# A change to a kernel

A Trainium2 kernel in Tile. Each change is traced through the code before it is run; then its result is given, and at the end why.

## The inputs

From the reference program:

~~~python
D_MODEL = 1024
BATCH = 1
SEQ = 256
DEPTH = 2
HEAD_DIM = 64
N_HEADS_A = 8
N_KV_A = 2
HPG_A = N_HEADS_A // N_KV_A
N_HEADS_B = 8
N_HEADS = N_HEADS_A + N_HEADS_B
WIDTH_A = N_HEADS_A * HEAD_DIM
WIDTH_B = N_HEADS_B * HEAD_DIM
MIX_WIDTH = WIDTH_A + WIDTH_B
KV_A = N_KV_A * HEAD_DIM
IN_SPLITS = (WIDTH_A, KV_A, KV_A, KV_A, KV_A, KV_A, KV_A, N_HEADS_A * 3, WIDTH_B, WIDTH_B, WIDTH_B)
IN_WIDTH = sum(IN_SPLITS)
CMP_LEN = 32
CMP_STRIDE = 16
CMP_HIDDEN = 256
SEL_BLOCK = 64
SEL_TOPK = 16
WIN_A = 512
NSA_QBLOCK = 64
DIL_PAIRS = ((128, 1), (512, 4), (2048, 16))
N_BUCKETS = 32
MAX_DISTANCE = 2048
D_FF = 2816
N_EXPERTS = 8
TOP_K = 2
D_FF_EXPERT = 3584
MOE_CHUNK = 256
RMS_EPS = 1e-6
NEG = -1e30
SCALE = HEAD_DIM ** -0.5
kernel_name = 'hymba_nsa_dilated_moe_trunk'
_drawn_inputs = setup_inputs
def setup_inputs(seed: int = 0) -> dict:
    key = jax.random.key(seed)
    k = jax.random.split(key, 24)
    n_dense = (DEPTH + 1) // 2
    n_moe = DEPTH // 2
    def nrm(kk, shape, scale):
        return jax.random.normal(kk, shape, jnp.float32) * scale
    def gain(kk, shape):
        return 1.0 + 0.02 * jax.random.normal(kk, shape, jnp.float32)
    return {
        'x': nrm(k[0], (BATCH, SEQ, D_MODEL), 1.0),
        'rel_bias': nrm(k[1], (N_BUCKETS, N_HEADS), 0.5),
        'attn_norm': gain(k[2], (DEPTH, D_MODEL)),
        'w_in': nrm(k[3], (DEPTH, D_MODEL, IN_WIDTH), D_MODEL ** -0.5),
        'nsa_q_norm': gain(k[4], (DEPTH, HEAD_DIM)),
        'nsa_k_norm': gain(k[5], (DEPTH, 3, HEAD_DIM)),
        'cmp_pos': nrm(k[6], (DEPTH, 2, CMP_LEN, HEAD_DIM), 0.1),
        'cmp_w1': nrm(k[7], (DEPTH, 2, CMP_LEN * HEAD_DIM, CMP_HIDDEN), (CMP_LEN * HEAD_DIM) ** -0.5),
        'cmp_b1': nrm(k[8], (DEPTH, 2, CMP_HIDDEN), 0.01),
        'cmp_w2': nrm(k[9], (DEPTH, 2, CMP_HIDDEN, HEAD_DIM), CMP_HIDDEN ** -0.5),
        'dil_q_norm': gain(k[10], (DEPTH, HEAD_DIM)),
        'dil_k_norm': gain(k[11], (DEPTH, HEAD_DIM)),
        'out_norm': gain(k[12], (DEPTH, MIX_WIDTH)),
        'w_out': nrm(k[13], (DEPTH, MIX_WIDTH, D_MODEL), MIX_WIDTH ** -0.5),
        'ffn_norm': gain(k[14], (DEPTH, D_MODEL)),
        'ffn_w_gate': nrm(k[15], (n_dense, D_MODEL, D_FF), D_MODEL ** -0.5),
        'ffn_w_up': nrm(k[16], (n_dense, D_MODEL, D_FF), D_MODEL ** -0.5),
        'ffn_w_down': nrm(k[17], (n_dense, D_FF, D_MODEL), D_FF ** -0.5),
        'router_w': nrm(k[18], (n_moe, D_MODEL, N_EXPERTS), D_MODEL ** -0.5),
        'exp_w_gate': nrm(k[19], (n_moe, N_EXPERTS, D_MODEL, D_FF_EXPERT), D_MODEL ** -0.5),
        'exp_w_up': nrm(k[20], (n_moe, N_EXPERTS, D_MODEL, D_FF_EXPERT), D_MODEL ** -0.5),
        'exp_w_down': nrm(k[21], (n_moe, N_EXPERTS, D_FF_EXPERT, D_MODEL), D_FF_EXPERT ** -0.5),
    }
def setup_inputs(seed=0):
    import zlib
    import numpy as np
    out = dict(_drawn_inputs(seed))
    spreads = {}
    factors = {'nsa_k_norm': 3.559, 'cmp_b1': 3.361, 'dil_q_norm': 2.712, 'dil_k_norm': 3.335}
    for name, (base, spread) in spreads.items():
        noise = np.random.default_rng([zlib.crc32(name.encode()), seed]).standard_normal(out[name].shape)
        drawn = base * np.exp(spread * noise) if base else spread * noise
        out[name] = jnp.asarray(drawn.astype(out[name].dtype))
    for name, factor in factors.items():
        out[name] = (out[name] * factor).astype(out[name].dtype)
    return out
~~~

## The kernel

This version passes the check below. Parts that the changes do not touch are left out, as marked.

~~~python
import math
from contextlib import ExitStack
import numpy as np
import concourse.bass as bass
import concourse.tile as tile
from concourse import mybir
from concourse._compat import with_exitstack
F32 = mybir.dt.float32
F32R = mybir.dt.float32r
BF16 = mybir.dt.bfloat16
I32 = mybir.dt.int32
U32 = mybir.dt.uint32
AF = mybir.ActivationFunctionType
ALU = mybir.AluOpType
AX = mybir.AxisListType
PSUM = bass.MemoryType.PSUM
DRAM = bass.MemoryType.DRAM
S = 256
NT = 2
D = 1024
KD = 8
# ... lines 22 to 25 left out
NE = 8
FE = 3584
EPS = 1e-6
# ... lines 29 to 32 left out
C_ID, C_TRI, C_IOTA, C_BDM, C_VALID, C_END = 0, 128, 256, 386, 394, 396
R_AN, R_FN, R_ON, R_POS, R_B1, R_END = 0, 16, 32, 48, 112, 120
# ... lines 35 to 41 left out
N_HI, N_LO = 4, 3
class Weights:
# ... lines 44 to 47 left out
        self.raw = {}
# ... lines 49 to 55 left out
                t = self.raw_pool.tile([128, 2048], F32, name="raw", tag=self.spare[self.loaded])
            else:
                t = self.raw_pool.tile([128, 2048], F32, name="raw", tag="raw", bufs=self.n_raw)
# ... lines 59 to 61 left out
    def take_raw(self, i):
        self.load(i + 1)
        _, nk, w = self.specs[i]
        return self.raw.pop(i)[:, :nk * w].rearrange("p (k w) -> p k w", w=w)
    def next_raw(self):
        while self.used in self.plain:
            self.used += 1
        raw = self.take_raw(self.used)
        _, nk, w = self.specs[self.used]
# ... lines 71 to 75 left out
    def take(self):
        raw, nk, w = self.next_raw()
        out = []
        step = max(1, 1024 // w // 2 * 2)
# ... lines 80 to 93 left out
    def hi(self):
        ws = self.ws
        if ws.used < len(ws.specs):
            raw, nk, w = ws.next_raw()
            src = raw.rearrange("p k w -> p (k w)")
            hi = self.pool.tile([128, 2048], F32R, name="whi", tag="ehi", bufs=N_HI)
            ws.nc.scalar.activation(hi, src, AF.Copy)
            self.his.append((src, hi, nk, w))
    def lo(self):
        if self.his:
            src, hi, nk, w = self.his.pop(0)
            lo = self.pool.tile([128, 2048], F32R, name="wlo", tag="elo", bufs=N_LO)
            self.ws.nc.vector.tensor_tensor(out=lo, in0=src, in1=hi.bitcast(F32), op=ALU.subtract)
            self.full.append([(hi[:, i * w:(i + 1) * w], lo[:, i * w:(i + 1) * w]) for i in range(nk)])
            self.freed += 1
            self.ws.load(self.freed + self.deep)
# ... lines 110 to 112 left out
def trunk_kernel(ctx: ExitStack, tc: tile.TileContext, T: dict, out: bass.AP):
    nc = tc.nc
    pe, act, dve, pool, sp = nc.tensor, nc.scalar, nc.vector, nc.gpsimd, nc.sync
    const = ctx.enter_context(tc.tile_pool(name="const", bufs=1))
    main = ctx.enter_context(tc.tile_pool(name="main", bufs=1))
    ps = ctx.enter_context(tc.tile_pool(name="ps", bufs=2, space=PSUM))
    dram = ctx.enter_context(tc.tile_pool(name="dram", bufs=1, space=DRAM))
    def bank(tag, bufs, name):
        return ps.tile([128, 512], F32, name=name, tag=tag, bufs=bufs)
    def mm_bank(name):
        return bank("mm", MM, name)
    def tr_bank(name):
        return bank("tr", TR, name)
    def cmp_bank(name):
# ... lines 127 to 139 left out
    MOE_CHUNKS = [(c, 512) for c in range(0, FE, 512)]
    for l in range(L):
        w = T["w_in"][l]
        for c0, cw in A_CHUNKS:
            cols(w, 0, 4, c0, cw)
            cols(w, 4, 4, c0, cw)
        for i, (c0, cw) in enumerate(B_CHUNKS):
# ... lines 147 to 166 left out
        else:
            seq = [(e, c) for e in range(NE) for c in range(len(MOE_CHUNKS))]
            first = len(specs)
            for i in range(len(seq) + 1):
# ... lines 171 to 175 left out
                if i > 0:
                    pe_, pc = seq[i - 1]
# ... lines 178 to 194 left out
    ident = cc[:, C_ID:C_ID + 128]
    tri = cc[:, C_TRI:C_TRI + 128]
    iota = cc[:, C_IOTA:C_IOTA + NE]
    slot = cc[:, C_IOTA + 1:C_IOTA + 129]
# ... lines 199 to 208 left out
    def column(row, n=1):
        first = R_FN if row >= R_FN else R_AN
        return vectors[first][:, row - first:row - first + n]
    def gain(row, l, k):
        return column(row + l * KD + k)
    def late_constants():
        vec1 = const.tile([R_END - R_FN, 128], F32, name="vec1")
        for row, end, v in ((R_FN, R_ON, T["ffn_norm"].rearrange("l (k p) -> (l k) p", p=128)),
                            (R_ON, R_POS, T["out_norm"].rearrange("l (k p) -> (l k) p", p=128)),
                            (R_POS, R_B1, T["cmp_pos"].rearrange("l v (q r) d -> (l v q) (r d)", r=2)),
                            (R_B1, R_END, T["cmp_b1"].rearrange("l v (u p) -> (l v u) p", p=128))):
# ... lines 220 to 231 left out
        wr = const.tile([128, KD, NE], F32, name="wr")
# ... lines 233 to 235 left out
        hg = const.tile([128, 12], F32, name="hg")
# ... lines 237 to 240 left out
    ones = const.tile([128, 128], BF16, name="ones")
    dve.memset(ones, 1.0)
    before = const.tile([128, 128], BF16, name="before")
# ... lines 244 to 255 left out
    def rsqrt(ms, shape, name):
        y = main.tile(shape, F32, name=f"y_{name}", tag="rs_y_" + name, bufs=2)
        w = main.tile(shape, F32, name=f"w_{name}", tag="rs_w_" + name)
        ish = main.tile(shape, I32, name=f"i_{name}", tag="rs_i_" + name)
# ... lines 260 to 262 left out
        for _ in range(3):
# ... lines 264 to 267 left out
    def mean_eps(ss, shape, n, name):
        ms = main.tile(shape, F32, name=f"ms_{name}", tag="rs_m_" + name, bufs=2)
        dve.tensor_scalar(out=ms, in0=ss, scalar1=1.0 / n, scalar2=EPS, op0=ALU.mult, op1=ALU.add)
        return ms
    def row_rstd(src, n, name):
        ss = main.tile([128, NT], F32, name="ss", tag="ss_" + name, bufs=2)
        for t in range(NT):
            junk = main.tile([128, D], BF16, name="junk", tag="junk")
            act.activation(junk[:, :n], src[t], AF.Square, accum_out=ss[:, t:t + 1])
        return rsqrt(mean_eps(ss, [128, NT], n, name), [128, NT], name)
    def split_psum(hi, lo, src, scale=None):
# ... lines 279 to 310 left out
    def residual(c0, cw, y, scale=None):
# ... lines 312 to 318 left out
        hi = main.tile([128, KD, S], F32R, name="uhi", tag="uhi")
        lo = main.tile([128, KD, S], F32R, name="ulo", tag="ulo")
# ... lines 321 to 338 left out
    def attention(l, apool, hi, lo, following):
# ... lines 340 to 351 left out
        def back_to_front(tbl, hd, x0, n, step=1):
            last = tbl.shape[-1] - 1 - x0
            return tbl[:, hd, last:(last - n * step if last >= n * step else None):-step]
        rs = row_rstd(h, D, "h")
# ... lines 356 to 359 left out
        def project(c0, cw, off=0):
# ... lines 361 to 366 left out
        def head_rstd(src, n, name, scale=None):
            ss = apool.tile([128, NT, n], F32, name="hss", tag="hss_" + name)
            for t in range(NT):
# ... lines 370 to 374 left out
                dve.tensor_reduce(out=ss[:, t, :], in_=sq[:, :n * HD].rearrange("p (n d) -> p n d", d=HD),
                                  axis=AX.X, op=ALU.add)
# ... lines 377 to 380 left out
        def norm_heads(dst, pj, c0, name, paired=False):
# ... lines 382 to 414 left out
        def branch(units, t, scores, vpj, tbl, banks):
            J = 128 * (t + 1)
            x0 = 128 * (1 - t)
            nj = t + 1
            def front(u, k):
# ... lines 420 to 423 left out
                for i, (hd, _, _, den) in enumerate(u):
# ... lines 425 to 427 left out
                    act.activation(ns[:, c], ns[:, c], AF.Exp, bias=mn[:, i:i + 1], scale=-1.0,
                                   accum_out=den[:, hd:hd + 1])
# ... lines 430 to 445 left out
            for k, u in enumerate(units):
                _, ns = front(u, k)
# ... lines 448 to 450 left out
        def combine(o, den, t, br):
            r = apool.tile([128, 8], F32, name="rd", tag="rd", bufs=2)
            dve.reciprocal(out=r, in_=den)
            cf = apool.tile([128, 8], F32, name="cf", tag="cf", bufs=2)
            if br == 0 and t == 0:
                dve.scalar_tensor_tensor(out=cf, in0=r, scalar=valid, in1=g3[:, t, :, br],
                                         op0=ALU.mult, op1=ALU.mult)
            else:
                dve.tensor_tensor(out=cf, in0=r, in1=g3[:, t, :, br], op=ALU.mult)
            dst = oa[:, t, :]
            if br != 1:
                dst = main.tile([128, 512], F32, name="part", tag="junk")
            dve.tensor_tensor(out=dst.rearrange("p (i d) -> p i d", d=HD), in0=o.rearrange("p (i d) -> p i d", d=HD),
                              in1=cf.unsqueeze(2).to_broadcast([128, 8, HD]), op=ALU.mult)
            if br != 1:
                dve.tensor_tensor(out=oa[:, t, :], in0=oa[:, t, :], in1=dst, op=ALU.add)
# ... lines 467 to 473 left out
        def compress(kv):
            b = cmp_bank("xt").rearrange("p (i t) -> p i t", i=4)
            for i in range(4):
                pe.transpose(b[:, i, :], kv[:, i].rearrange("p r d -> p (r d)"), ident)
            for v in range(2):
                for g in range(2):
                    x = b[:, 2 * v + g, 0:120].rearrange("p (n q) -> p q n", q=8)
                    pos = column(R_POS + l * 32 + v * 16, 16)
                    for half in range(2):
                        x = b[:, 2 * v + g, half * 8:half * 8 + 120].rearrange("p (n q) -> p q n", q=8)
                        dve.tensor_tensor(out=xp[v][:, half * 8:(half + 1) * 8, g, 0:NCMP], in0=x,
                                          in1=pos[:, half * 8:(half + 1) * 8].unsqueeze(2).to_broadcast([128, 8, NCMP]),
                                          op=ALU.add)
            hb = cmp_bank("hid")
# ... lines 488 to 498 left out
            b2 = cmp_bank("hidT")
            pe.transpose(b2[:, 0:128], hs, ident)
            gelu = apool.tile([128, 4, 4, 32], F32, name="gelu", tag="xp0")
            x, y, th, ge = [gelu[:, i] for i in range(4)]
            b1 = column(R_B1 + l * 4, 4)
            dve.tensor_tensor(out=x, in0=b2[:, 0:128].rearrange("p (i n) -> p i n", n=32),
                              in1=b1.unsqueeze(2).to_broadcast([128, 4, 32]), op=ALU.add)
            dve.tensor_tensor(out=y, in0=x, in1=x, op=ALU.mult)
            dve.tensor_scalar(out=y, in0=y, scalar1=0.044715, scalar2=1.0, op0=ALU.mult, op1=ALU.add)
            dve.tensor_tensor(out=y, in0=y, in1=x, op=ALU.mult)
            act.activation(th, y, AF.Tanh, scale=GELU_C)
            dve.scalar_tensor_tensor(out=ge, in0=th, scalar=1.0, in1=x, op0=ALU.add, op1=ALU.mult)
            gr = apool.tile([128, 2, 2, 4, 16], F32, name="gr")
            for u in range(2):
                dve.tensor_copy(gr[:, u], ge[:, 2 + u].rearrange("p (g n) -> p g n", g=2).unsqueeze(2)
                                .to_broadcast([128, 2, 4, 16]))
            b3 = cmp_bank("kvc")
# ... lines 516 to 523 left out
            dve.tensor_tensor(out=bd, in0=b3[:, 64:64 + HD].unsqueeze(1).to_broadcast([128, 8, HD]),
                              in1=bdm.unsqueeze(2).to_broadcast([128, 8, HD]), op=ALU.mult)
            sq = apool.tile([32, HD], F32, name="ksq")
            ss = apool.tile([32, 1], F32, name="kss")
            act.activation(sq, kc[:, 0, :], AF.Square, accum_out=ss)
            r = rsqrt(mean_eps(ss, [32, 1], HD, "kc"), [32, 1], "kc")
            dve.tensor_scalar(out=kc[:, 1, :], in0=kc[:, 0, :], scalar1=r, scalar2=None, op0=ALU.mult)
            dve.tensor_copy(kc[:, 0, :], kc[:, 1, :])
            b4 = cmp_bank("kcT")
            pe.transpose(b4[:, 0:32], kc.rearrange("p r d -> p (r d)"), ident[:32, :32])
            kct = apool.tile([128, 2, 16], F32, name="kct")
            dve.memset(kct, 0.0)
            for g in range(2):
                p = slice(g * 64, g * 64 + 64)
                act.activation(kct[p, g, :], b4[p, g * 16:g * 16 + 16], AF.Copy, scale=hg[p, 2 + l * 3:3 + l * 3])
            return bd, kct
        def compressed(t, qh, ql, kct, bd):
            b = tr_bank("cs")[:, 0:128].rearrange("p (i g n) -> p i g n", g=2, n=16)
# ... lines 542 to 546 left out
            x0 = 31 + 128 * (1 - t)
            for g in range(2):
                c = slice(g * 4, g * 4 + 4)
                dve.tensor_tensor(out=cs[:, c, :], in0=b[:, :, g, 0:NCMP],
                                  in1=back_to_front(ta[g], slice(0, 4), x0, NCMP, 16), op=ALU.add)
            mn = apool.tile([128, 8], F32, name="cmn", tag="cmn")
            dve.tensor_reduce(out=mn, in_=cs, axis=AX.X, op=ALU.min)
            dve.tensor_tensor(out=cs, in0=cs, in1=mn.unsqueeze(2).to_broadcast([128, 8, NCMP]), op=ALU.subtract)
            act.activation(cp[t][:, :, 0:NCMP], cs, AF.Exp, scale=-1.0)
            den = apool.tile([128, 8], F32, name="cden", tag="cden")
            dve.tensor_reduce(out=den, in_=cp[t][:, :, 0:NCMP], axis=AX.X, op=ALU.add)
            b = tr_bank("cpT")
            pe.transpose(b[:, 0:128], cp[t].rearrange("p i n -> p (i n)"), ident)
# ... lines 560 to 564 left out
        def group_a(dq):
            q = main.tile([128, 2, 4, S], F32R, name="qta", tag="x2")
# ... lines 567 to 571 left out
            heads_t((kh[:, 0:1], kl[:, 0:1]), pa, 256, 1, hg[:, 3 + l * 3:4 + l * 3])
            heads_t((kh[:, 1:2], kl[:, 1:2]), pa, 512, 1, hg[:, 4 + l * 3:5 + l * 3])
# ... lines 574 to 576 left out
            act.activation(e3, pa[:, :, 768:792], AF.Exp, scale=-1.0)
            dve.tensor_scalar(out=e3, in0=e3, scalar1=1.0, scalar2=None, op0=ALU.add)
            dve.reciprocal(out=g3.rearrange("p t i b -> p t (i b)"), in_=e3)
            for t in range(NT):
                J = 128 * (t + 1)
                o = [acc_bank(f"o{br}") for br in range(2)]
                den = [apool.tile([128, 8], F32, name=f"den{br}", tag="den", bufs=4) for br in range(2)]
                def scores(b, u):
                    for i in range(0, len(u), 2):
                        g, qi = divmod(u[i][0], 4)
                        p = slice(g * 64, g * 64 + 64)
                        c = slice(t * 128, (t + 1) * 128)
# ... lines 589 to 600 left out
        def group_b(ob):
            qkt = main.tile([128, 8, S], F32, name="qktb", tag="x4")
            qt, kt = qkt[:, 0:4], qkt[:, 4:8]
            heads_t(kt, pb, 512, 4, hg[:, 10 + l:11 + l])
            heads_t(qt, pb, 0, 4, qg[:, 8 + l:9 + l])
            for t in range(NT):
# ... lines 607 to 609 left out
                den = apool.tile([128, 8], F32, name="den", tag="den", bufs=4)
                def scores(b, u):
                    for i, (hd, _, _, _) in enumerate(u):
                        qi, r = divmod(hd, 2)
                        p = slice(r * 64, r * 64 + 64)
# ... lines 615 to 619 left out
                rd = apool.tile([128, 8], F32, name="rd", tag="rd", bufs=2)
                dve.reciprocal(out=rd, in_=den)
                dve.tensor_tensor(out=ob[:, t, :].rearrange("p (i d) -> p i d", d=HD),
                                  in0=o.rearrange("p (i d) -> p i d", d=HD),
                                  in1=rd.unsqueeze(2).to_broadcast([128, 8, HD]), op=ALU.mult)
        def w_out(oh, ol, scale, banks, after=None):
            for c in range(2):
                w = ws.take()
                for g0, cw in column_groups(c, after is not None):
                    y = out_banks(banks[c], cw)
                    g = slice(g0, g0 + cw)
                    for t in range(NT):
                        s = slice(t * 128, (t + 1) * 128)
# ... lines 633 to 635 left out
                    if after is not None:
                        after(c * 512 + g0, cw)
# ... lines 638 to 644 left out
        po = main.tile([128, 8, S], F32R, name="po", tag="uhi")
        transpose_split([oa[:, t, :] for t in range(NT)], R_ON, l, po[:, 0:4], po[:, 4:8], range(4))
        ra = row_rstd([oa[:, t, :] for t in range(NT)], 512, "oa")
        ob = apool.tile([128, NT, 512], F32, name="ob", tag="o")
        group_b(ob)
        pob = main.tile([128, 8, S], F32R, name="pob", tag="x4")
        transpose_split([ob[:, t, :] for t in range(NT)], R_ON, l, pob[:, 0:4], pob[:, 4:8], range(4, 8))
        w_out(po[:, 0:4], po[:, 4:8], ra, (mm_bank, mm_bank))
        rb = row_rstd([ob[:, t, :] for t in range(NT)], 512, "ob")
        nxt, after = following()
        w_out(pob[:, 0:4], pob[:, 4:8], rb, (mm_bank, acc_bank), after)
        return nxt
    def ffn(l, hi, lo):
        rs = row_rstd(h, D, "h")
        th, tl = [[main.tile([128, 8, S], F32R, name=name, tag=f"x{x0 + i}") for i in range(3)]
                  for name, x0 in (("th", 1), ("tl", 4))]
        def turn(c0, cw, hc):
            for f in range(0, cw // 128, 2):
                b = tr_bank("fT")
                for j in range(2):
                    for t in range(NT):
                        pe.transpose(b[:, j * S + t * 128:j * S + (t + 1) * 128],
                                     hc[:, t, (f + j) * 128:(f + j + 1) * 128], ident)
                i, k = divmod(c0 // 128 + f, 8)
                split_psum(th[i][:, k:k + 2, :].rearrange("p k t -> p (k t)"),
                           tl[i][:, k:k + 2, :].rearrange("p k t -> p (k t)"), b)
        for i, (c0, cw) in enumerate(FFN_CHUNKS):
            gh = main.tile([128, 2, NT, 512], F32, name="gh", tag=("x0", "x7")[i % 2])
            sg, hc = gh[:, 0], gh[:, 1]
            gb = [mm_bank("fg") for _ in range(NT)]
            dense(gb, hi, lo, cw)
            for t in range(NT):
                act.activation(sg[:, t, :cw], gb[t][:, :cw], AF.Silu, scale=rs[:, t:t + 1])
            ub = [acc_bank("fu") for _ in range(NT)]
            dense(ub, hi, lo, cw)
            for t in range(NT):
                dve.scalar_tensor_tensor(out=hc[:, t, :cw], in0=ub[t][:, :cw], scalar=rs[:, t:t + 1],
                                         in1=sg[:, t, :cw], op0=ALU.mult, op1=ALU.mult)
            turn(c0, cw, hc)
        hi, lo = parts()
        for c, bank in enumerate((mm_bank, acc_bank)):
            y = [bank("y") for _ in range(NT)]
            for k in range(KFF):
                if k % 4 == 0:
                    w = ws.take()
                for t in range(NT):
                    s = slice(t * 128, (t + 1) * 128)
                    product3(y[t], th[k // 8][:, k % 8, s], tl[k // 8][:, k % 8, s], *w[k % 4], k == 0, k == KFF - 1)
# ... lines 693 to 743 stand in the diff
            dve.scalar_tensor_tensor(out=own, in0=again, scalar=few[:, e:e + 1], in1=slot, op0=ALU.mult, op1=ALU.add)
            for t in reversed(range(NT)):
                dve.tensor_scalar(out=so[:, t, :], in0=own, scalar1=pos[:, t, e:e + 1], scalar2=None,
                                  op0=ALU.is_equal)
            x = main.tile([128, KD, 2, 128], F32R, name="xe", tag=("ulo", "uhi")[e % 2])
            held[e] = [so, x]
        def gather(e, k):
            so, x = held[e][:2]
            b = tr_bank("ga")
            for j in range(4):
                f = slice((k + j) * 128, (k + j + 1) * 128)
                for t in range(NT):
                    pe.matmul(b[:, j * 128:(j + 1) * 128], hg[:, t, f], so[:, t, :], start=(t == 0), stop=(t == NT - 1))
            return x[:, k:k + 4], b
        def upper(x, b):
            act.activation(x[:, :, 0, :], b.rearrange("p (k t) -> p k t", k=4), AF.Copy)
        def lower(x, b):
            dve.tensor_tensor(out=x[:, :, 1, :], in0=b.rearrange("p (k t) -> p k t", k=4),
                              in1=x[:, :, 0, :].bitcast(F32), op=ALU.subtract)
        def rstd_of(e):
            so = held[e][0]
            b = tr_bank("rl")
            for t in range(NT):
                pe.matmul(b[:, 0:1], so[:, t, :], rs[:, t:t + 1], start=(t == 0), stop=(t == NT - 1))
            rl = mpool.tile([128, 1], F32, name="rl", tag="rl", bufs=2)
# ... lines 769 to 791 stand in the diff
            for t in range(NT):
                pe.transpose(b[:, t * 128:(t + 1) * 128], so[:, t, :], ident)
            for t in range(NT):
                pe.matmul(b[:, 256:257], so[:, t, :], gte[:, t, e:e + 1], start=(t == 0), stop=(t == NT - 1))
            st = mpool.tile([128, S], F32R, name="st", tag="st", bufs=3)
            act.activation(st, b[:, 0:256], AF.Copy)
# ... lines 798 to 812 stand in the diff
            def many():
                for b, k, wh, wl, first, last in steps:
                    product3(b, x[:, k, HI], x[:, k, LO], wh, wl, first, last)
            def few():
                for b, k, wh, wl, first, last in steps:
                    pe.matmul(b, x[:, k, MIX], wh, start=first, stop=False)
                    pe.matmul(b, x[:, k, MIX], wl, start=False, stop=last)
            if mix:
                by_number(e, many, few)
            else:
                many()
        def up(e, x, b, half, mix):
            terms(e, x, mix, [(b, k, wh, wl, k == 0, k == KD - 1) for k, (wh, wl) in enumerate(flow.take(), half * 4)])
        def down(e, c, ht, y, half):
            terms(e, ht, True, [(y[n], half * 2 + i, wh[:, n * 512:(n + 1) * 512], wl[:, n * 512:(n + 1) * 512],
                                 c + half + i == 0, c == len(MOE_CHUNKS) - 1 and half + i == 2)
                                for i, (wh, wl) in enumerate(flow.take()) for n in range(2)])
        def turn(e, hc):
            b = tr_bank("eT")
            def many():
                for f in range(4):
                    pe.transpose(b[:, f * 128:(f + 1) * 128], hc[:, f * 128:(f + 1) * 128], ident)
            def few():
                for f in range(4):
                    pe.matmul(b[:, f * 128:(f + 1) * 128], hc[:, f * 128:(f + 1) * 128], both, start=True, stop=True)
            by_number(e, many, few)
            return mpool.tile([128, 4, 2, 128], F32R, name="eth", tag="eth"), b
        def weigh(gs, y, yhl, lower):
            for n in range(2):
                f = slice(n * 512, (n + 1) * 512)
                if lower:
                    dve.scalar_tensor_tensor(out=yhl[:, 1, f], in0=y[n], scalar=gs, in1=yhl[:, 0, f].bitcast(F32),
                                             op0=ALU.mult, op1=ALU.subtract)
                else:
                    act.activation(yhl[:, 0, f], y[n], AF.Copy, scale=gs)
        def scatter(c, t, first, pair):
            f = slice(c * 512, (c + 1) * 512)
            b = tr_bank("scat")
            for i, (st, yhl) in enumerate(pair):
                for j in range(2):
                    pe.matmul(b, st[:, t * 128:(t + 1) * 128], yhl[:, j, f], start=(i + j == 0), stop=(i + j == 2))
            return t, f, first, b
        def gain_of(t, f, first, b):
            dve.tensor_tensor(out=acc[t][:, f], in0=(h if first else acc)[t][:, f], in1=b, op=ALU.add)
        last = len(MOE_CHUNKS) - 1
# ... lines 858 to 869 stand in the diff
                    _, x, rl, _ = held[e]
                    b = mm_bank("eg")
                    up(e, x, b, 0, False)
                    flow.hi()
                    flow.lo()
                    up(e, x, b, 1, False)
                    sg = mpool.tile([128, 512], F32, name="esg", tag="esg")
                    act.activation(sg, b, AF.Silu, scale=rl)
                    add = scatter(*left.pop(0)) if left else None
                    flow.hi()
                    flow.lo()
                    if add:
                        gain_of(*add)
                    b = mm_bank("eu")
                    up(e, x, b, 0, True)
                    flow.hi()
                    flow.lo()
                    up(e, x, b, 1, True)
                    dve.scalar_tensor_tensor(out=sg, in0=b, scalar=rl, in1=sg, op0=ALU.mult, op1=ALU.mult)
                    flow.hi()
                    flow.lo()
                if prev:
                    pe_, pc, ht = prev
                    if pc == 0:
                        y = [acc_bank("ey") for _ in range(2)]
# ... lines 895 to 910 stand in the diff
                        lower(*g)
                    if pc == last:
                        st, gs = pair[-1]
                        yhl = main.tile([128, 2, D], F32R, name="yhl", tag=f"x{1 + pe_ % 2}")
# ... lines 915 to 921 stand in the diff
                    ht, b = turn(e, sg)
                    upper(ht, b)
# ... lines 924 to 929 stand in the diff
                        if c == 2:
                            slots(e + 1)
                        if c == 5:
                            rstd_of(e + 1)
            while left:
                gain_of(*scatter(*left.pop(0)))
        def store():
            for n in range(2):
                for t in range(NT):
                    f = slice(n * 512, (n + 1) * 512)
                    sp.dma_start(out=out[0, t * 128:(t + 1) * 128, f], in_=acc[t][:, f])
        store()
        with tc.If(over > 0):
            beyond(l, mpool, acc, pos, gte, rs)
            store()
    def beyond(l, mpool, acc, pos, gte, rs):
        pg = mpool.tile([128, 2, NT, NE], F32, name="pg")
        dve.tensor_scalar(out=pg[:, 0], in0=pos, scalar1=-128.0, scalar2=None, op0=ALU.add)
        dve.tensor_copy(pg[:, 1], gte)
        keep = dram.tile([128, 2 * NT, NE], F32, name="keep")
        sp.dma_start(out=keep, in_=pg.rearrange("p a t e -> p (a t) e"))
        def piece(src, nk, w):
            t = main.tile([128, 2048], F32, name="raw", tag="raw", bufs=N_RAW).rearrange("p (k w) -> p k w", w=w)
            sp.dma_start(out=t, in_=src.rearrange("e (k p) f -> p (e k) f", p=128))
            return t
        with tc.For_i(0, NE, 1) as e:
            es = bass.ds(e, 1)
            c = mpool.tile([128, 2 * NT, 1], F32, name="bc", tag="bc")
            sp.dma_start(out=c, in_=keep[:, :, es])
            so = mpool.tile([128, NT, 128], F32, name="bso", tag="so", bufs=2)
            for t in range(NT):
                dve.tensor_scalar(out=so[:, t, :], in0=slot, scalar1=c[:, t, :], scalar2=None, op0=ALU.is_equal)
            b = tr_bank("bq")
            for i in range(2):
                for t in range(NT):
                    pe.matmul(b[:, i:i + 1], so[:, t, :], c[:, NT + t, :] if i == 0 else rs[:, t:t + 1],
                              start=(t == 0), stop=(t == NT - 1))
            gs = mpool.tile([128, 2], F32, name="bgs", tag="rl", bufs=2)
            dve.tensor_copy(gs, b[:, 0:2])
            x = main.tile([128, KD, 128], F32, name="bx", tag="uhi")
            for k in range(KD):
                b = tr_bank("bg")
                f = slice(k * 128, (k + 1) * 128)
                for t in range(NT):
                    pe.matmul(b[:, 0:128], h[t][:, f], so[:, t, :], start=(t == 0), stop=(t == NT - 1))
                act.activation(x[:, k, :], b[:, 0:128], AF.Copy, scale=gain(R_FN, l, k))
            y = [acc_bank("by") for _ in range(2)]
            for n in range(len(MOE_CHUNKS)):
                f = slice(n * 512, (n + 1) * 512)
                gu = []
                for w in ("exp_w_gate", "exp_w_up"):
                    b = mm_bank("bgu")
                    for half in range(2):
                        wt = piece(T[w][l // 2, es, half * 512:(half + 1) * 512, f], 4, 512)
                        for kk in range(4):
                            k = half * 4 + kk
                            pe.matmul(b, x[:, k, :], wt[:, kk, :], start=(k == 0), stop=(k == KD - 1))
                    gu.append(b)
                sg = mpool.tile([128, 512], F32, name="bsg", tag="esg")
                act.activation(sg, gu[0], AF.Silu, scale=gs[:, 1:2])
                hc = sg
                dve.scalar_tensor_tensor(out=hc, in0=gu[1], scalar=gs[:, 1:2], in1=sg, op0=ALU.mult, op1=ALU.mult)
                b = tr_bank("bT")
                for j in range(4):
                    pe.transpose(b[:, j * 128:(j + 1) * 128], hc[:, j * 128:(j + 1) * 128], ident)
                ht = mpool.tile([128, 512], F32, name="bht", tag="eth")
                act.activation(ht, b, AF.Copy)
                for half in range(2):
                    r0 = n * 512 + half * 256
                    wt = piece(T["exp_w_down"][l // 2, es, r0:r0 + 256, :], 2, D)
                    for kk in range(2):
                        k = half * 2 + kk
                        for m in range(2):
                            pe.matmul(y[m], ht[:, k * 128:(k + 1) * 128], wt[:, kk, m * 512:(m + 1) * 512],
                                      start=(n + k == 0), stop=(n == len(MOE_CHUNKS) - 1 and k == 3))
            b = tr_bank("bp")
            for t in range(NT):
                pe.transpose(b[:, t * 128:(t + 1) * 128], so[:, t, :], ident)
            st = mpool.tile([128, S], F32, name="bst", tag="st", bufs=3)
            act.activation(st, b[:, 0:256], AF.Copy)
            for m in range(2):
                f = slice(m * 512, (m + 1) * 512)
                ys = mpool.tile([128, 512], F32, name="bys", tag="esg")
                act.activation(ys, y[m], AF.Copy, scale=gs[:, 0:1])
                for t in range(NT):
                    b = tr_bank("bs")
                    pe.matmul(b, st[:, t * 128:(t + 1) * 128], ys, start=True, stop=True)
                    dve.tensor_tensor(out=acc[t][:, f], in0=acc[t][:, f], in1=b, op=ALU.add)
    hi, lo = parts()
    for c in range(2):
        lift(R_AN, 0, c * 512, 512, hi, lo)
    hg, qg, relb, w2, wr = late_constants()
    for l in range(L):
        def to_ffn():
            hi, lo = parts()
            return (hi, lo), lambda c0, cw: lift(R_FN, l, c0, cw, hi, lo)
        def to_moe():
            ht = main.tile([128, KD, S], F32, name="ht", tag="uhi")
# ... lines 1028 to 1040 stand in the diff
            nxt = attention(l, apool, hi, lo, to_moe if l % 2 else to_ffn)
        if l % 2 == 0:
            hi, lo = ffn(l, *nxt)
        else:
            parts_scope.close()
            with tc.tile_pool(name=f"moe{l}", bufs=1) as mpool:
                moe(l, mpool, *nxt)
def _constants():
    pack = np.zeros((128, C_END), np.float32)
    r = np.arange(128)
    pack[:, C_ID:C_ID + 128] = np.eye(128)
    pack[:, C_TRI:C_TRI + 128] = r[:, None] < r[None, :]
    pack[:, C_IOTA:C_IOTA + 129] = np.arange(129)[None, :]
    pack[:, C_BDM:C_BDM + 8] = 0.5 * (r[:, None] // 16 == np.arange(8)[None, :])
    pack[:, C_VALID] = r >= 31
    d = np.arange(512) - 255
    dist = np.maximum(d, 0)
    scaled = np.log(np.maximum(dist, 1).astype(np.float32) / np.float32(16)) / np.float32(math.log(2048 / 16))
    large = np.minimum(16 + (scaled * np.float32(16)).astype(np.int32), 31)
    bucket = np.where(dist < 16, dist, large)
    onehot = (np.arange(32)[:, None] == bucket[None, :]).astype(np.float32)
    cnt = (d <= 128).astype(np.float32) + (d % 4 == 0) + (d % 16 == 0)
    neg = np.zeros((16, 512), np.float32)
# ... lines 1064 to 1069 left out
_OUTS = [((1, S, D), 'float32')]
# ... lines 1071 to 1093 left out
~~~

## The check

Each version is built for the chip and then run in the instruction-level simulator with its race detector on. The run must end, and the outputs must be finite and agree with the reference within bounds. A version can fail by a data race, a semaphore race, a deadlock, NaN or inf, wrong values, a read of memory that it has not written, or a refusal by the build. The simulator fills memory that was never written with NaN and refuses most reads of bytes that still belong to an earlier tile. Tile gives a tile its slot at its first write; tiles of one tag take their slots in the order in which the code first writes them, while other ready work may be reordered; a deadlock over slots is found when the kernel is built. The race detector takes semaphore waits and drains, with what follows from them, as order. Queue order serves between TensorE's matmuls and transposes, except in the row-tile case below; on another engine it does not order a compute instruction's write after an earlier compute instruction's read, whatever the distance. It also counts as data races, when nothing orders them, two engines on one PSUM bank and 32-partition quadrant, reads included; two matmuls from different row tiles of one tiling mode into one bank and quadrant; and two Pool instructions in which different Q7 cores both read or both write the same 16 partitions, the cores being counted from each operand's start partition. A wait on an engine's compute instruction covers its earlier compute instructions. Most reads of SBUF or PSUM bytes last written under another tensor's name are refused, padding included.

## Change 1, to the kernel above

~~~diff
--- before.py
+++ after.py
@@ -693,51 +693,43 @@
             residual(c * 512, 512, y)
             lift(R_AN, l + 1, c * 512, 512, hi, lo)
         return hi, lo
-    def moe(l, mpool, ht, hg):
-        wg = mpool.tile([128, KD, NE], F32, name="wg")
-        dve.tensor_tensor(out=wg, in0=wr, in1=column(R_FN + l * KD, KD).unsqueeze(2).to_broadcast([128, KD, NE]), op=ALU.mult)
-        lb = [mm_bank("lg")[:, 0:NE] for _ in range(NT)]
-        for k in range(KD):
-            for t in range(NT):
-                pe.matmul(lb[t], ht[:, k, t * 128:(t + 1) * 128], wg[:, k, :], start=(k == 0), stop=(k == KD - 1))
+    def moe(l, mpool, lb, hg, scale_rest):
         mx = mpool.tile([128, NT, 8], F32, name="mx")
         ix = mpool.tile([128, NT, 8], U32, name="ix")
-        for t in range(NT):
-            dve.max(out=mx[:, t, :], in_=lb[t])
-            dve.max_index(out=ix[:, t, :], in_max=mx[:, t, :], in_values=lb[t])
         fx = mpool.tile([128, NT, 8], F32, name="fx")
-        dve.tensor_copy(fx, ix)
+        one = [mpool.tile([128, NT, NE], F32, name=f"one{i}") for i in range(2)]
+        sel = mpool.tile([128, NT, NE], BF16, name="sel")
+        pos = mpool.tile([128, NT, NE], F32, name="pos")
+        few = mpool.tile([128, NE], F32, name="few")
+        number = mpool.tile([128, NE], I32, name="number")
+        most = mpool.tile([128, 1], F32, name="most")
+        flag = mpool.tile([128, 1], I32, name="flag")
+        both = mpool.tile([128, 128], F32, name="both")
+        gt = mpool.tile([128, 2, NT], F32, name="gt")
+        gte = mpool.tile([128, NT, NE], F32, name="gte")
+        acc = [mpool.tile([128, D], F32, name=f"acc{t}") for t in range(NT)]
+        again = tri
         ie = iota.unsqueeze(1).to_broadcast([128, NT, NE])
         def per_expert(v):
             return v.unsqueeze(2).to_broadcast([128, NT, NE])
-        one = [mpool.tile([128, NT, NE], F32, name=f"one{i}") for i in range(2)]
-        sel = mpool.tile([128, NT, NE], BF16, name="sel")
-        for i in range(2):
-            dve.tensor_tensor(out=one[i], in0=ie, in1=per_expert(fx[:, :, i]), op=ALU.is_equal)
-        dve.tensor_tensor(out=sel, in0=one[0], in1=one[1], op=ALU.add)
-        rb = tr_bank("rk")
-        pe.matmul(rb[:, 0:NE], before, sel[:, 0, :], start=True, stop=True)
-        pe.matmul(rb[:, NE:2 * NE], ones, sel[:, 0, :], start=True, stop=False)
-        pe.matmul(rb[:, NE:2 * NE], before, sel[:, 1, :], start=False, stop=True)
-        pos = mpool.tile([128, NT, NE], F32, name="pos")
-        dve.scalar_tensor_tensor(out=pos, in0=rb[:, 0:2 * NE].rearrange("p (t e) -> p t e", t=NT), scalar=1.0, in1=sel,
-                                 op0=ALU.add, op1=ALU.mult)
-        cb = tr_bank("count")
-        for t in range(NT):
-            pe.matmul(cb[:, 0:NE], ones, sel[:, t, :], start=(t == 0), stop=(t == NT - 1))
-        few = mpool.tile([128, NE], F32, name="few")
-        dve.tensor_scalar(out=few, in0=cb[:, 0:NE], scalar1=64.0, scalar2=None, op0=ALU.is_le)
-        number = mpool.tile([128, NE], I32, name="number")
-        dve.tensor_copy(number, cb[:, 0:NE])
-        most = mpool.tile([128, 1], F32, name="most")
-        dve.tensor_reduce(out=most, in_=cb[:, 0:NE], axis=AX.X, op=ALU.max)
-        again = tri
-        dve.memset(again[:, 0:64], 0.0)
-        dve.memset(again[:, 64:128], -64.0)
-        both = mpool.tile([128, 128], F32, name="both")
-        for i in range(2):
-            dve.tensor_tensor(out=both[:, i * 64:(i + 1) * 64], in0=ident[:, 0:64], in1=ident[:, 64:128], op=ALU.add)
-        rs = row_rstd(h, D, "h")
+        ss = main.tile([128, NT], F32, name="ss", tag="ss_h", bufs=2)
+        rs = main.tile([128, NT], F32, name="y_h", tag="rs_y_h", bufs=2)
+        def squares():
+            for t in range(NT):
+                junk = main.tile([128, D], BF16, name="junk", tag="junk")
+                act.activation(junk, h[t], AF.Square, accum_out=ss[:, t:t + 1])
+        def rstd_steps():
+            ms = main.tile([128, NT], F32, name="ms_h", tag="rs_m_h", bufs=2)
+            w = main.tile([128, NT], F32, name="w_h", tag="rs_w_h")
+            ish = main.tile([128, NT], I32, name="i_h", tag="rs_i_h")
+            yield dve.tensor_scalar(out=ms, in0=ss, scalar1=1.0 / D, scalar2=EPS, op0=ALU.mult, op1=ALU.add)
+            yield dve.tensor_single_scalar(out=ish, in_=ms.bitcast(I32), scalar=1, op=ALU.logical_shift_right)
+            yield dve.tensor_scalar(out=rs.bitcast(I32), in0=ish, scalar1=-1.0, scalar2=float(0x5f3759df),
+                                    op0=ALU.mult, op1=ALU.add)
+            for _ in range(3):
+                yield dve.tensor_tensor(out=w, in0=rs, in1=rs, op=ALU.mult)
+                yield dve.scalar_tensor_tensor(out=w, in0=w, scalar=-0.5, in1=ms, op0=ALU.mult, op1=ALU.mult)
+                yield dve.scalar_tensor_tensor(out=rs, in0=w, scalar=1.5, in1=rs, op0=ALU.add, op1=ALU.mult)
         def slots(e):
             so = mpool.tile([128, NT, 128], F32, name="so", tag="so", bufs=2)
             own = so[:, 0, :]
@@ -769,23 +761,6 @@
             dve.tensor_copy(rl, b[:, 0:1])
             held[e] += rl, pe.value_load(number[0:1, e:e + 1], min_val=0, max_val=S)
         held = {}
-        slots(0)
-        for k in (0, 4):
-            x = gather(0, k)
-            upper(*x)
-            lower(*x)
-        rstd_of(0)
-        gt = mpool.tile([128, 2, NT], F32, name="gt")
-        dve.tensor_tensor(out=gt[:, 1, :], in0=mx[:, :, 1], in1=mx[:, :, 0], op=ALU.subtract)
-        dve.tensor_tensor(out=gt[:, 1, :], in0=gt[:, 1, :], in1=rs, op=ALU.mult)
-        act.activation(gt[:, 1, :], gt[:, 1, :], AF.Exp)
-        dve.tensor_scalar(out=gt[:, 0, :], in0=gt[:, 1, :], scalar1=1.0, scalar2=None, op0=ALU.add)
-        dve.reciprocal(out=gt[:, 0, :], in_=gt[:, 0, :])
-        dve.tensor_tensor(out=gt[:, 1, :], in0=gt[:, 1, :], in1=gt[:, 0, :], op=ALU.mult)
-        gte = mpool.tile([128, NT, NE], F32, name="gte")
-        for i in range(2):
-            dve.tensor_tensor(out=one[i], in0=one[i], in1=per_expert(gt[:, i, :]), op=ALU.mult)
-        dve.tensor_tensor(out=gte, in0=one[0], in1=one[1], op=ALU.add)
         def place(e):
             so = held[e][0]
             b = tr_bank("pl")
@@ -798,15 +773,11 @@
             gs = mpool.tile([128, 1], F32, name="gs", tag="gs", bufs=2)
             dve.tensor_copy(gs, b[:, 256:257])
             return st, gs
-        flag = mpool.tile([128, 1], I32, name="flag")
-        dve.tensor_scalar(out=flag, in0=most, scalar1=-128.0, scalar2=0.0, op0=ALU.add, op1=ALU.max)
-        over = nc.values_load(flag[0:1, 0:1], min_val=0, max_val=128)
-        acc = [mpool.tile([128, D], F32, name=f"acc{t}") for t in range(NT)]
-        def by_number(e, many, few):
+        def by_number(e, many, fewer):
             with tc.If(held[e][3] > 64) as cond:
                 many()
             with cond.Else():
-                few()
+                fewer()
         HI, LO, MIX = slice(0, 128), slice(128, 256), slice(64, 192)
         def terms(e, x, mix, steps):
             x = x.rearrange("p k i t -> p k (i t)")
@@ -858,12 +829,69 @@
         seq = [(e, c) for e in range(NE) for c in range(len(MOE_CHUNKS))]
         left, pair = [], []
         flow = Flow(ws, mpool, DEEP)
+        def router():
+            rstd = rstd_steps()
+            squares()
+            for t in range(NT):
+                dve.max(out=mx[:, t, :], in_=lb[t])
+            for t in range(NT):
+                dve.max_index(out=ix[:, t, :], in_max=mx[:, t, :], in_values=lb[t])
+            flow.hi()
+            dve.tensor_copy(fx, ix)
+            for i in range(2):
+                dve.tensor_tensor(out=one[i], in0=ie, in1=per_expert(fx[:, :, i]), op=ALU.is_equal)
+            dve.tensor_tensor(out=sel, in0=one[0], in1=one[1], op=ALU.add)
+            next(rstd)
+            next(rstd)
+            rb = tr_bank("rk")
+            pe.matmul(rb[:, 0:NE], before, sel[:, 0, :], start=True, stop=True)
+            pe.matmul(rb[:, NE:2 * NE], ones, sel[:, 0, :], start=True, stop=False)
+            pe.matmul(rb[:, NE:2 * NE], before, sel[:, 1, :], start=False, stop=True)
+            cb = tr_bank("count")
+            for t in range(NT):
+                pe.matmul(cb[:, 0:NE], ones, sel[:, t, :], start=(t == 0), stop=(t == NT - 1))
+            dve.scalar_tensor_tensor(out=pos, in0=rb[:, 0:2 * NE].rearrange("p (t e) -> p t e", t=NT), scalar=1.0,
+                                     in1=sel, op0=ALU.add, op1=ALU.mult)
+            dve.tensor_scalar(out=few, in0=cb[:, 0:NE], scalar1=64.0, scalar2=None, op0=ALU.is_le)
+            next(rstd)
+            slots(0)
+            x0 = gather(0, 0)
+            flow.hi()
+            upper(*x0)
+            x1 = gather(0, 4)
+            upper(*x1)
+            flow.hi()
+            scale_rest()
+            flow.lo()
+            lower(*x0)
+            for _ in rstd:
+                pass
+            lower(*x1)
+            dve.tensor_copy(number, cb[:, 0:NE])
+            flow.lo()
+            dve.tensor_reduce(out=most, in_=cb[:, 0:NE], axis=AX.X, op=ALU.max)
+            dve.tensor_scalar(out=flag, in0=most, scalar1=-128.0, scalar2=0.0, op0=ALU.add, op1=ALU.max)
+            for i in range(2):
+                dve.tensor_tensor(out=both[:, i * 64:(i + 1) * 64], in0=ident[:, 0:64], in1=ident[:, 64:128],
+                                  op=ALU.add)
+            rstd_of(0)
+            dve.tensor_tensor(out=gt[:, 1, :], in0=mx[:, :, 1], in1=mx[:, :, 0], op=ALU.subtract)
+            dve.tensor_tensor(out=gt[:, 1, :], in0=gt[:, 1, :], in1=rs, op=ALU.mult)
+            flow.lo()
+            act.activation(gt[:, 1, :], gt[:, 1, :], AF.Exp)
+            flow.hi()
+        def gates():
+            dve.tensor_scalar(out=gt[:, 0, :], in0=gt[:, 1, :], scalar1=1.0, scalar2=None, op0=ALU.add)
+            dve.reciprocal(out=gt[:, 0, :], in_=gt[:, 0, :])
+            dve.tensor_tensor(out=gt[:, 1, :], in0=gt[:, 1, :], in1=gt[:, 0, :], op=ALU.mult)
+            for i in range(2):
+                dve.tensor_tensor(out=one[i], in0=one[i], in1=per_expert(gt[:, i, :]), op=ALU.mult)
+            dve.tensor_tensor(out=gte, in0=one[0], in1=one[1], op=ALU.add)
         with tc.manual_schedule():
+            pool.memset(again[:, 0:64], 0.0)
+            pool.memset(again[:, 64:128], -64.0)
             prev = None
-            for _ in range(N_HI):
-                flow.hi()
-            for _ in range(N_LO):
-                flow.lo()
+            router()
             for step in seq + [None]:
                 e, c = step or (NE, 0)
                 if step:
@@ -895,16 +923,23 @@
                     down(pe_, pc, ht, y, 0)
                     flow.hi()
                     flow.lo()
+                    final = step == seq[-1]
+                    if final:
+                        nxt, b = turn(e, sg)
+                        upper(nxt, b)
+                        lower(nxt, b)
                     g = None
                     if step and e + 1 < NE and c in (3, 4):
                         g = gather(e + 1, (c - 3) * 4)
                     down(pe_, pc, ht, y, 1)
-                    if step:
+                    if final:
+                        ht = nxt
+                    elif step:
                         ht, b = turn(e, sg)
                         upper(ht, b)
                     flow.hi()
                     flow.lo()
-                    if step:
+                    if step and not final:
                         lower(ht, b)
                     if g:
                         upper(*g)
@@ -915,7 +950,7 @@
                         weigh(gs, y, yhl, False)
                         weigh(gs, y, yhl, True)
                         pair[-1] = st, yhl
-                        if pe_ % 2:
+                        if pe_ % 2 or pe_ == NE - 2:
                             left.extend((n, t, pe_ == 1, pair) for n in range(2) for t in range(NT))
                             pair = []
                 elif step:
@@ -924,6 +959,10 @@
                     lower(ht, b)
                 if step:
                     prev = e, c, ht
+                    if (e, c) == (0, 0):
+                        gates()
+                    if (e, c) == (0, 2):
+                        over = nc.values_load(flag[0:1, 0:1], min_val=0, max_val=128)
                     if c == 1:
                         pair.append(place(e))
                     if e + 1 < NE:
@@ -1028,13 +1067,22 @@
             row = main.tile([128, D], F32, name="row", tag="x1")
             v = T["ffn_norm"][l]
             sp.dma_start(out=row, in_=bass.AP(tensor=v.tensor, offset=v.offset, ap=[[0, 128], [1, D]]))
-            hg = main.tile([128, NT, D], F32, name="hg_rows", tag="x0")
+            rows_g = main.tile([128, NT, D], F32, name="hg_rows", tag="x0")
+            wg = const.tile([128, KD, NE], F32, name="wg")
+            dve.tensor_tensor(out=wg, in0=wr, in1=column(R_FN + l * KD, KD).unsqueeze(2).to_broadcast([128, KD, NE]),
+                              op=ALU.mult)
+            lb = [bank("lg")[:, 0:NE] for bank in (cmp_bank, mm_bank)]
+            def scale_rows(f):
+                for t in range(NT):
+                    dve.tensor_tensor(out=rows_g[:, t, f], in0=h[t][:, f], in1=row[:, f], op=ALU.mult)
             def after(c0, cw):
                 turn_h(c0, cw, ht)
-                f = slice(c0, c0 + cw)
-                for t in range(NT):
-                    dve.tensor_tensor(out=hg[:, t, f], in0=h[t][:, f], in1=row[:, f], op=ALU.mult)
-            return (ht, hg), after
+                for k in range(c0 // 128, (c0 + cw) // 128):
+                    for t in range(NT):
+                        pe.matmul(lb[t], ht[:, k, t * 128:(t + 1) * 128], wg[:, k, :], start=(k == 0), stop=(k == KD - 1))
+                if c0 + cw <= 512:
+                    scale_rows(slice(c0, c0 + cw))
+            return (lb, rows_g, lambda: scale_rows(slice(512, D))), after
         with tc.tile_pool(name=f"attn{l}", bufs=1) as apool:
             if l == 0:
                 bias_rows(apool)
~~~

### Trace

1. The diff in its order.
- `moe` now takes `lb, hg, scale_rest`; router tiles are declared up front; `squares` and `rstd_steps` replace `row_rstd`, on tags `ss_h`, `rs_y_h`, `rs_m_h`, `rs_w_h`, `rs_i_h`.
- The eager `slots(0)`, gather, `rstd_of(0)` and gate block goes.
- The `flag`/`over` block goes; `few` becomes `fewer` in `by_number`.
- `router()` and `gates()` are added and run under `manual_schedule`; `again` is set by `pool.memset`.
- The last step runs `turn` before `down(..., 1)`, on tag `eth`.
- The pair flush adds `pe_ == NE - 2`.
- `over` is loaded at (0, 2).
- `to_moe` forms `wg` in `const`, `lb` in a cmp and an mm bank, and `rows_g` (tag `x0`) by `scale_rows`, partly deferred.

2. Router tiles declared up front. `mx`, `ix`, `fx`, `one`, `sel`, `pos`, `few`, `number`, `most`, `flag`, `both`, `gt`, `gte` keep their shapes. Is each written before it is read? `max` fills `mx`, `max_index` fills `ix`, then the copy fills `fx`, `is_equal` fills `one`, and the add fills `sel`. `pos` and `few` come before `slots(0)`, which reads both. `number` comes before `rstd_of(0)`, whose `value_load(number[0:1, e:e + 1])` needs it. `both` precedes any `turn`. These close by position.

3. The generator. It yields 3 instructions, then 3 × 3 = 9, so 12. `next(rstd)` runs twice, then once, and `for _ in rstd` takes the remaining 9. The first yield reads `ss`, written by `squares()` at the top of `router`. `rs` is complete before `rstd_of(0)` and before `gt[:, 1, :]` is multiplied by it. `ish` and `ms` are written before use.

4. Flow counts. The old prologue was 4 `hi` and 3 `lo`. In `router`, `hi` is called after `max_index`, after `gather(0, 0)`, after `upper(*x1)` and at the end: 4. `lo` is called after `scale_rest()`, after `number` and before the Exp: 3. At the first `lo`, three entries sit in `his`, so none is skipped. The counts agree with `N_HI, N_LO = 4, 3`.

5. `pool.memset(again...)`. SBUF F32 is legal for GpSimd, which cannot touch only PSUM. `again` is `tri`, read earlier; Tile orders the write after that read, and `slots(0)` after the write.

6. `rb` groups. The matmul into columns 0:8 starts and stops before columns 8:16 start in the same bank, so the second `start` clears bits of a finished group only. The Trainium skill's PSUM page says `first_mm` clears bits and leaves data, so columns 0:8 stay readable.

7. `lb`. `start` at k == 0 and `stop` at k == 7, in two different banks, so neither group clears the other. `wg` is formed from `wr` and the gain column before `after` runs. One mm slot is held from the first `after` until `max_index`. Does `w_out` run out of mm slots meanwhile? With `c == 1` the y banks come from `acc_bank`; `MM`, `out_banks` and `column_groups` are left out, so this cannot be settled here.

8. `rows_g`. The writer is `scale_rows(f)`: `dve.tensor_tensor(out=rows_g[:, t, f], ...)`. In `after`, the guard is `if c0 + cw <= 512:`. `w_out` calls `after(c * 512 + g0, cw)`. For c = 0 the groups lie in 0:512 and pass the guard. For c = 1, c0 is at least 512, so c0 + cw exceeds 512 and nothing is scaled. Columns 512:1024 are written only by the lambda `scale_rows(slice(512, D))`, passed as `scale_rest`.

9. Does every reader of columns 512:1024 come after `scale_rest()`? The reader is `gather`: `f = slice((k + j) * 128, (k + j + 1) * 128)` and `pe.matmul(..., hg[:, t, f], so[:, t, :], ...)`, with `hg` the parameter bound to `rows_g`. For `gather(0, 0)`, j = 0..3 gives columns 0:512, already scaled. For `gather(0, 4)`, j = 0 gives 512:640, a middle trip j = 2 gives 768:896, and j = 3 gives 896:1024. The router's order is `x0 = gather(0, 0)`, `flow.hi()`, `upper(*x0)`, `x1 = gather(0, 4)`, `upper(*x1)`, `flow.hi()`, `scale_rest()`.

10. Could dependency tracking move `scale_rest` ahead? Tile derives dependencies from code order. The read comes first, so the pair is a write after a read: the DVE write waits for the matmul. Nothing makes the matmul wait for the write, and `scale_rest` is called nowhere else. The matmul thus reads columns 512:1024 of tag `x0` while those bytes hold what an earlier tile left there (`gh` of `ffn` used `x0`) or nothing at all. Neither is `hg_rows` data. This read is refused whatever the timing.

11. The early final `turn`. `eth` takes `mpool`'s `bufs=1`. `upper(nxt, b)` is the first write of the new tile, while the old `ht` is still read by `down(pe_, pc, ht, y, 1)`. Is that a cycle? ScalarE's `upper` waits for that `down` on TensorE; `down` needs `y`, the old `ht` and weights from `flow.take()`. Those weights were split by `flow.hi()` and `flow.lo()` several turns earlier, ahead of `upper` on ScalarE's queue and of `lower` on VectorE's. By data it is a stall; whether `manual_schedule` insists on more than per-engine order is not visible, so a build-time deadlock remains possible, not shown.

12. Flush at `pe_ == 6`. `pair` has one entry, so `i + j` reaches 0 and 1 only and `stop=(i + j == 2)` is never true. The Trainium skill's PSUM page says `last_mm` has no observable effect and a mid-group read is allowed, so on the chip values stand. `pe_ == 7` flushes its own entry likewise.

13. `gates()` at (0, 0) precedes `place(0)` at c == 1, which reads `gte`. `over` is loaded at (0, 2), after `flag`, and before `tc.If(over > 0)`.

14. Weighing. The read in steps 9 and 10 is certain on every schedule: half of expert 0's gather reads columns of `hg_rows` with no earlier writer. The slot wait of step 11 and the bank count of step 7 are only possible faults. The forecast is a refused read of unwritten bytes, or of bytes still belonging to another tile.

Verdict before the run: it reads memory that it has not written, or goes out of bounds (chance of passing: 4 in 100).

### Result

The version deadlocked.

~~~text
DeadlockException: Deadlock detected!
Tile raw_4835 (needed by I-4836, InstDMACopy from kernel.py::59) is waiting for a slot of tag 'raw' (without tag= or offset=, a tile's tag is its name) of pool 'main' (bufs=4); all of that tag's slots are held by raw_4751, raw_4753, raw_4755, raw_4757.
Tile ga_4819 (needed by I-4820, InstMatmult from kernel.py::748) is waiting for a slot of tag 'tr' of pool 'ps' (bufs=2); all of that tag's slots are held by count_4796, ga_4807.
If the tiles on a line above must be live at the same time, raise bufs= for their tag or give some of them another tag.
  line 1137, in kernel: with _tile.TileContext(nc) as tc:
~~~

## Why change 1 failed

Another version passed the same check. Against the failing version:

~~~diff
--- before.py
+++ after.py
@@ -821,7 +821,7 @@
             b = tr_bank("scat")
             for i, (st, yhl) in enumerate(pair):
                 for j in range(2):
-                    pe.matmul(b, st[:, t * 128:(t + 1) * 128], yhl[:, j, f], start=(i + j == 0), stop=(i + j == 2))
+                    pe.matmul(b, st[:, t * 128:(t + 1) * 128], yhl[:, j, f], start=(i + j == 0), stop=(i + 1 == len(pair) and j == 1))
             return t, f, first, b
         def gain_of(t, f, first, b):
             dve.tensor_tensor(out=acc[t][:, f], in0=(h if first else acc)[t][:, f], in1=b, op=ALU.add)
@@ -858,10 +858,10 @@
             x0 = gather(0, 0)
             flow.hi()
             upper(*x0)
+            scale_rest()
             x1 = gather(0, 4)
             upper(*x1)
             flow.hi()
-            scale_rest()
             flow.lo()
             lower(*x0)
             for _ in rstd:
~~~

The message names `ga_4819` waiting for a `tr` slot while `count_4796` and `ga_4807` hold both. In `router()`, `rk` and `count` take the two slots; `gather(0, 0)` then takes the one that `pos` frees, and `x1 = gather(0, 4)`, the fourth tile of the tag in `router()`, needs a slot while those two are still live.

- `count` lives until `number` and `most` are formed, both after `lower(*x1)`, which itself reads the second gather's bank.
- `ga_4807` lives until `lower(*x0)`, a vector instruction.

In the failing text `scale_rest()` precedes `lower(*x0)` on that engine. It writes `rows_g` columns 512:1024, which `gather(0, 4)` reads earlier in code order, so it waits for those matmuls. They wait for a slot, the slot waits for `lower(*x0)`, and `lower(*x0)` waits behind `scale_rest()`, because the router is written inside `tc.manual_schedule()`; that this keeps each engine's order is likely, as the message does not state the edge.

`raw_4835` follows from this: the first `flow.lo()`, also behind `scale_rest()`, is what would release a `raw` slot.

The rule comes from the code and the message: at least one of the tag's slots must have a release that does not depend on the tile waiting for a slot. Putting `scale_rest()` before `x1 = gather(0, 4)` makes the write wait for no such matmul, so `lower(*x0)` frees a slot. That is a cure. The old kernel had all of `hg` scaled in `after`, and read the counts before its gathers.

On a chip. The build stops while the instructions are being ordered, so no program exists and nothing reaches a chip.

The trace in hindsight. Steps 8 to 10 found the misplaced `scale_rest()` and even said the vector write waits for the matmul, but step 10 stopped at the unwritten read and called it refused whatever the timing. The refusal belongs to a run, and the build stopped first. No step counted tag `tr`, whose two slots the message confirms. Step 7 counted only mm banks, and step 11 looked for a cycle at the last `turn`.

The printed code shows it: the value of `TR` is left out, but `count` stays live past `lower(*x1)`, the first `ga` past `scale_rest()`, and another `tr_bank` is requested while both are live. With two slots the cycle closes.

The unwritten read of step 9 is real in the code, though not run, and the passing version lacks it, since `scale_rest()` now precedes the reading gather. Step 14 therefore ranked a later fault first.

To carry over. When a deferred write is placed after a gather that reads the same columns, follow its write-after-read wait through the engine's order, and list which slots of the gather's tag are released only by instructions queued behind that write. A build-time slot cycle comes before any read that the simulator refuses.
